# A change to a kernel

A Trainium2 kernel in raw Bass. Each change is traced through the code before it is run; then its result is given, and at the end why.

## The inputs

From the reference program:

~~~python
D_MODEL = 2048
BATCH = 1
SEQ = 256
DEPTH = 1
D_CONV = 512
N_CONV_GROUPS = 4
D_ATT = 1024
N_HEADS = 8
HEAD_DIM = 128
D_CFM = 512
N_CFM_GROUPS = 4
D_MIX = D_CONV + D_ATT + D_CFM
D_IN = 3 * D_CONV + 3 * D_ATT + 2 * D_CFM
SHORT_CONV_W = 3
CFM_CONV_W = 31
MOBA_BLOCK = 256
MOBA_TOPK = 3
Q_CHUNK = 64
N_GROUPS = 4
EXPERTS_PER_GROUP = 8
N_EXPERTS = N_GROUPS * EXPERTS_PER_GROUP
TOPK_IN_GROUP = 2
D_EXPERT = 512
ROW_BLOCK = 128
EPS = 1e-6
NEG = -1e30
kernel_name = 'hymba_parallel_conv_moba_conformer_hmoe'
_drawn_inputs = setup_inputs
def setup_inputs(seed: int = 0) -> dict:
    key = jax.random.key(seed)
    ks = jax.random.split(key, 20)
    L, D = DEPTH, D_MODEL
    def nrm(k, shape, scale):
        return jax.random.normal(k, shape, jnp.float32) * scale
    return {
        'x': nrm(ks[0], (BATCH, SEQ, D), 1.0),
        'norm1_g': 1.0 + nrm(ks[1], (L, D), 0.01),
        'w_in': nrm(ks[2], (L, D, D_IN), D ** -0.5),
        'conv_a_w': nrm(ks[3], (L, SHORT_CONV_W, D_CONV), SHORT_CONV_W ** -0.5),
        'conv_c_w': nrm(ks[4], (L, CFM_CONV_W, D_CFM), CFM_CONV_W ** -0.5),
        'conv_c_b': nrm(ks[5], (L, D_CFM), 0.01),
        'ln_c_g': 1.0 + nrm(ks[6], (L, D_CFM), 0.01),
        'ln_c_b': nrm(ks[7], (L, D_CFM), 0.01),
        'w_out': nrm(ks[8], (L, D_MIX, D), D_MIX ** -0.5),
        'norm2_g': 1.0 + nrm(ks[9], (L, D), 0.01),
        'router_g_w': nrm(ks[10], (L, D, N_GROUPS), D ** -0.5),
        'router_g_b': nrm(ks[11], (L, N_GROUPS), 0.01),
        'router_e_w': nrm(ks[12], (L, D, N_EXPERTS), D ** -0.5),
        'router_e_b': nrm(ks[13], (L, N_EXPERTS), 0.01),
        'w_gate': nrm(ks[14], (L, N_EXPERTS, D, D_EXPERT), D ** -0.5),
        'w_up': nrm(ks[15], (L, N_EXPERTS, D, D_EXPERT), D ** -0.5),
        'w_down': nrm(ks[16], (L, N_EXPERTS, D_EXPERT, D), D_EXPERT ** -0.5),
        'final_g': 1.0 + nrm(ks[17], (D,), 0.01),
    }
def setup_inputs(seed=0):
    import zlib
    import numpy as np
    out = dict(_drawn_inputs(seed))
    spreads = {}
    factors = {'norm1_g': 2.909,
     'conv_c_b': 3.441,
     'ln_c_g': 14.004,
     'ln_c_b': 49.054,
     'norm2_g': 3.218,
     'router_g_b': 8.883,
     'router_e_b': 19.693,
     'final_g': 180.779}
    for name, (base, spread) in spreads.items():
        noise = np.random.default_rng([zlib.crc32(name.encode()), seed]).standard_normal(out[name].shape)
        drawn = base * np.exp(spread * noise) if base else spread * noise
        out[name] = __import__('jax').numpy.asarray(drawn.astype(out[name].dtype))
    for name, factor in factors.items():
        out[name] = (out[name] * factor).astype(out[name].dtype)
    return out
~~~

## The kernel

This version passes the check below. Parts that the changes do not touch are left out, as marked.

~~~python
from contextlib import ExitStack
import concourse.bass as bass
from concourse import mybir
ALU = mybir.AluOpType
ACT = mybir.ActivationFunctionType
AX = mybir.AxisListType
F32 = mybir.dt.float32
F32R = mybir.dt.float32r
I32 = mybir.dt.int32
U32 = mybir.dt.uint32
P = 128
S = 256
T = S // P
D = 2048
C = D // P
NB = 512
# ... lines 17 to 20 left out
GROUPS, PER_GROUP = 4, 8
E = GROUPS * PER_GROUP
SLOTS = 2 * S
OVER = 3
# ... lines 25 to 31 left out
N_FIRST = len(FIRST_BLOCKS)
N_HALVES = N_HEADS // HALF_HEADS
OUT_BLOCK0 = N_FIRST + 3 * N_HALVES
MOE_BLOCK0 = OUT_BLOCK0 + D // NB
# ... lines 36 to 41 left out
def hybrid_moe_program(nc, a, out, y_sorted):
    with ExitStack() as ctx:
        def sb(name, shape, dt=F32):
            return ctx.enter_context(nc.sbuf_tensor(name, shape, dt))
        def sem(name):
            return ctx.enter_context(nc.semaphore(name))
        x_tok = sb("x_tok", [P, T, D])
# ... lines 49 to 53 left out
        ZC = S + TAPS_A - 1
        HCW = S + TAPS_C - 1
        Q0, K0, V0 = 0, HALF_HEADS * S, 2 * HALF_HEADS * S
        CV0 = V0 + T * NB
# ... lines 58 to 62 left out
        zone_u = sb("zone_u", [P, max(Z0 + J * ZC, (C + 1) * SLOTS)])
        def u3(at, a_, b_, pat="p (a b) -> p a b"):
            return zone_u[:, at:at + a_ * b_].rearrange(pat, a=a_)
        hT_hi, hT_lo = (z[:, :].rearrange("p (c s) -> p c s", c=C) for z in (h_hi, h_lo))
        h_tok = u3(0, T, D)
# ... lines 68 to 73 stand in the diff
        sqT = u3(HC0, J, S)
        hcT, zT = u3(HC0, J, HCW), u3(Z0, J, ZC)
        logits, probs = u3(HC0, 2, SOFT), u3(HC0 + 2 * SOFT, 2, SOFT)
        probsT = zone_u[:, HC0 + 4 * SOFT:HC0 + 5 * SOFT]
        x_sorted = u3(0, C, SLOTS)
        x_sorted_pad = zone_u[:, C * SLOTS:C * SLOTS + P]
        win_hi, win_lo = (z[:, 0:C * P].rearrange("p (c n) -> p c n", c=C) for z in (h_hi, h_lo))
# ... lines 81 to 86 stand in the diff
        rstdT = sb("rstdT", [P, S])
# ... lines 88 to 102 stand in the diff
        over = sb("over", [P, 4, E])
        row_of = sb("row_of", [P, E + OVER])
        ramp = sb("ramp", [P, E])
        iota_row = sb("iota_row", [P, SLOTS])
        iota_p = sb("iota_p", [P, 1])
        start_i = sb("start_i", [1, E + OVER + 1], I32)
        over_i = sb("over_i", [1, 2 * OVER], I32)
        row_i = sb("row_i", [P, E + OVER], I32)
        row_now = sb("row_now", [P, 1], I32)
        slot_i = sb("slot_i", [P, 2 * T], I32)
        with ExitStack() as mixers:
            y_hi, y_lo = (mixers.enter_context(nc.sbuf_tensor(n, [P, C * S], F32R)) for n in ("y_hi", "y_lo"))
        y_rows = sb("y_rows", [P, D])
        silu_g = sb("silu_g", [P, NB])
        hidden = sb("hidden", [P, NB])
        final_w = sb("final_w", [P, D])
        yT_hi, yT_lo = (z[:, :].rearrange("p (c s) -> p c s", c=C) for z in (y_hi, y_lo))
        h2_hi, h2_lo = (z[:, :].rearrange("p (t d) -> p t d", t=T) for z in (y_hi, y_lo))
        h2_hi_c, h2_lo_c = (z[:, :].rearrange("p (t k c) -> p t c k", t=T, c=C) for z in (y_hi, y_lo))
        bank = [ctx.enter_context(nc.psum_tensor(f"bank{i}", [P, NB], F32)) for i in range(8)]
        x_loaded = [sem(f"x_loaded{t}") for t in range(T)]
        par_loaded = sem("par_loaded")
        router_loaded = sem("router_loaded")
        w_loaded = [sem(f"w_loaded{m}") for m in range(STAGES)]
        hi_made = sem("hi_made")
        lo_made = sem("lo_made")
# ... lines 129 to 138 stand in the diff
        turned = sem("turned")
        turned_h2 = sem("turned_h2")
        h2_lo_made = sem("h2_lo_made")
# ... lines 142 to 156 left out
        h2_hi_made = sem("h2_hi_made")
# ... lines 158 to 176 left out
        mixed_added = sem("mixed_added")
# ... lines 178 to 188 left out
        tables_ready = sem("tables_ready")
# ... lines 190 to 197 left out
        store_started = sem("store_started")
        rows_free = sem("rows_free")
        fg_loaded = sem("fg_loaded")
# ... lines 201 to 209 stand in the diff
        NMAX, ESUM, ERCP = small[:, 8:12], small[:, 12:16], small[:, 16:20]
        GM, GS, GR, PGRP, KM4 = (col(20 + 2 * i, 2) for i in range(5))
        EM, ES, ER, Q1, Q2, KM8 = (col(30 + 2 * i, 2) for i in range(6))
        GATE1, GATE2, TOP = col(42, 2), col(44, 2), col(46, 2)
        SLOT = small[:, 48:52]
        KOV, NONE = small[:, 52:55], small[:, 55:58]
# ... lines 216 to 218 left out
        CM = C // STAGES
        def chunk(n):
            return n + 1
        def columns(w, c0):
            return [w[:, m * CM:(m + 1) * CM, bass.ds(c0, NB)] for m in range(STAGES)]
# ... lines 224 to 226 left out
        def load(sp, b, chunks):
            for m, src in enumerate(chunks):
                if not (isinstance(b, int) and b == 0):
                    sp.wait_ge(lo_made, chunk(4 * b + (m - 4)))
                dst = stage[m][:, :]
                if len(src.shape) == 3:
                    dst = dst.rearrange("p (c n) -> p c n", c=CM)
                sp.dma_start(dst, src).then_inc(w_loaded[m], 16)
        def split_hi(act, b, br, m):
            act.wait_ge(w_loaded[m], b * 16 + 16)
            if not (isinstance(b, int) and 4 * b + m < PARTS):
                act.wait_ge(used, chunk(4 * b + (m - PARTS)))
            nc.scalar.activation(w_hi[(br + m) % PARTS][:, :], stage[m][:, :], ACT.Copy).then_inc(hi_made, 1)
        def split_lo(dve, b, br, m):
            i = (br + m) % PARTS
            dve.wait_ge(hi_made, chunk(4 * b + m))
            nc.vector.tensor_tensor(w_lo[i][:, :], stage[m][:, :], w_hi[i][:, :].bitcast(F32),
                                    ALU.subtract).then_inc(lo_made, 1)
        def x_sorted_from(first):
            return zone_u[:, bass.ds(first, C * SLOTS)].rearrange("p (c n) -> p c n", c=C)[:, :, 0:P]
        def g_block(e):
            return e * 3 + (MOE_BLOCK0 - 1)
# ... lines 249 to 252 left out
        def _(sp):
            for t in range(T):
                sp.dma_start(x_tok[:, t, :], a["x"][0, t * P:(t + 1) * P, :]).then_inc(x_loaded[t], 16)
            for row, src in ((R_WA, a["conv_a_w"][0]), (R_WC, a["conv_c_w"][0]), (R_CB, a["conv_c_b"]),
                             (R_LG, a["ln_c_g"]), (R_LB, a["ln_c_b"])):
                sp.dma_start(par[row:row + src.shape[0], :], src).then_inc(par_loaded, 16)
            sp.dma_start(g1[:, :], a["norm1_g"][0].rearrange("(p c) -> p c", c=C)).then_inc(par_loaded, 16)
            for n, c0 in enumerate(FIRST_BLOCKS):
                load(sp, n, columns(w_in, c0))
                if n == 0:
# ... lines 263 to 270 stand in the diff
            for b in range(D // NB):
                load(sp, OUT_BLOCK0 + b, columns(w_out, b * NB))
            load(sp, MOE_BLOCK0, expert(0, 0))
            load(sp, MOE_BLOCK0 + 1, expert(1, 0))
            sp.wait_ge(sorted_done, C)
            sp.dma_start(final_w[:, :], a["final_g"].rearrange("(o d) -> o d", o=1).broadcast_to([P, D])).then_inc(fg_loaded, 16)
            with sp.Fori(1, E) as e:
                load(sp, g_block(e), expert(0, e))
                load(sp, g_block(e) + 1, expert(1, e))
                load(sp, g_block(e) + 2, expert(2, e - 1))
            load(sp, g_block(E), expert(2, E - 1))
            sp.wait_ge(tables_ready, 1)
            flag = sp.value_load(over_i[0:1, OVER:OVER + 1], min_val=0, max_val=E)
            with sp.If(flag > 0):
                with sp.Fori(E, E + OVER) as t:
                    e = sp.value_load(over_i[0:1, bass.ds(t - E, 1)], min_val=0, max_val=E - 1)
                    for which in range(3):
                        load(sp, over_block(t) + which, expert(which, e))
            for t in range(T):
                sp.wait_ge(fin_ready, t + 1)
                sp.dma_start(out[t * P:(t + 1) * P, :], x_tok[:, t, :]).then_inc(stored, 16)
            sp.wait_ge(stored, 16 * T)
        @block.gpsimd
        def _(pool):
            step = [0]
            def link(ins):
                step[0] += 1
# ... lines 298 to 303 stand in the diff
                               base=0, pattern=[[-1, P]], channel_multiplier=1).then_inc(consts, 1)
            pool.iota(bias_d[:, 0:P], pattern=[[1, P]], base=0, channel_multiplier=-1,
                      allow_small_or_imprecise_dtypes=True)
# ... lines 307 to 315 left out
            pool.iota(ramp[:, :], pattern=[[-1, E]], base=E, channel_multiplier=0,
                      allow_small_or_imprecise_dtypes=True).then_inc(consts, 1)
            pool.iota(iota_p[:, :], pattern=[[1, 1]], base=0, channel_multiplier=1,
# ... lines 319 to 324 stand in the diff
            def store_rows(t):
                pool.wait_ge(y_act, 2 * t + 4)
                pool.wait_ge(y_dve, 2 * t + 4)
                pool.wait_ge(row_ready, t + 1)
                pool.sem_inc(store_started, 1)
                pool.indirect_dma_start(
                    out=y_sorted, out_offset=bass.IndirectOffsetOnAxis(ap=row_now[:, 0:1], axis=0),
                    in_=y_rows[:, :], in_offset=None, bounds_check=SLOTS - 1, oob_is_err=False).then_inc(y_stored, 16)
                pool.wait_ge(y_stored, 16 * t + 16)
                pool.sem_inc(rows_free, 1)
            pool.wait_ge(tables_ready, 1)
            with pool.Fori(0, E) as e:
                store_rows(e)
            flag = pool.value_load(over_i[0:1, OVER:OVER + 1], min_val=0, max_val=E)
            with pool.If(flag > 0):
                with pool.Fori(E, E + OVER) as t:
                    store_rows(t)
            for t in range(T):
                for k in range(2):
                    pool.indirect_dma_start(
                        out=stage[k * T + t][:, :], out_offset=None, in_=y_sorted,
                        in_offset=bass.IndirectOffsetOnAxis(ap=slot_i[:, k * T + t:k * T + t + 1], axis=0),
                        bounds_check=SLOTS - 1, oob_is_err=True).then_inc(gathered[t], 16)
        @block.scalar
        def _(act):
            step = [0]
            def link(ins):
# ... lines 352 to 357 stand in the diff
            act.wait_ge(mean_sq, 1)
            nc.scalar.activation(RT_, MS, ACT.Sqrt).then_inc(root, 1)
            act.wait_ge(par_loaded, 16 * 6)
# ... lines 361 to 366 left out
            def split_block(b, br, between):
                split_hi(act, b, br, 0)
                split_hi(act, b, br, 1)
                between()
                split_hi(act, b, br, 2)
                split_hi(act, b, br, 3)
            def nothing():
# ... lines 374 to 389 left out
            for j in range(J):
                act.wait_ge(ln_centred, j + 1)
                nc.scalar.activation(sqT[:, j, :], cvT[:, j, :], ACT.Square).then_inc(ln_square, 1)
# ... lines 393 to 395 left out
            with act.Fori(0, N_HALVES) as f:
                b0 = f * 3 + N_FIRST
                def q_out():
                    act.wait_ge(used, chunk(4 * b0 + 3))
                    for j in range(J):
                        nc.scalar.activation(qT[:, j, :], bank[4 + j][:, 0:S], ACT.Copy, scale=float(P) ** -0.5).then_inc(proj_act, 1)
# ... lines 402 to 411 left out
                for h in range(HALF_HEADS):
                    b = h % 2
                    act.wait_ge(neg_max, f * HALF_HEADS + (h + 1))
                    for lo, hi, i in ((0, P, 0), (P, 3 * P, 1)):
                        nc.scalar.activation(probs[:, b, lo:hi], logits[:, b, lo:hi], ACT.Exp,
                                             bias=NMAX[:, 2 * b + i:2 * b + i + 1],
                                             accum_out=ESUM[:, 2 * b + i:2 * b + i + 1]).then_inc(exps, 1)
# ... lines 419 to 423 left out
            for m in range(3):
                split_hi(act, OUT_BLOCK0, OUT_BLOCK0 % 3, m)
            act.wait_ge(ln_eps, 1)
            nc.scalar.activation(rstdT[:, :], rstdT[:, :], ACT.Sqrt).then_inc(ln_root, 1)
            for j in range(J):
                act.wait_ge(ln_scaled, j + 1)
                nc.scalar.activation(cvT[:, j, :], cvT[:, j, :], ACT.Silu, bias=parT[:, j, R_LB:R_LB + 1],
                                     scale=parT[:, j, R_LG:R_LG + 1]).then_inc(ln_out, 1)
            for j in range(J):
# ... lines 433 to 447 stand in the diff
                for i in range(2):
                    nc.scalar.activation(h2T[:, 2 * k + i, :], bank[k % 4][:, i * S:(i + 1) * S], ACT.Copy,
                                         scale=g2[:, 2 * k + i:2 * k + i + 1]).then_inc(turned_act, 1)
            for t in range(T):
                act.wait_ge(h_ready, T + t + 1)
                act.wait_ge(used, chunk(4 * MOE_BLOCK0 - 1))
                nc.scalar.activation(h2_hi[:, t, :], h_tok[:, t, :], ACT.Copy).then_inc(h2_hi_made, 1)
# ... lines 455 to 457 left out
            nc.scalar.activation(r8[:, 1], r8[:, 0], ACT.Exp).then_inc(rt, 1)
# ... lines 459 to 464 left out
            def window(t):
                first = act.value_load(start_i[0:1, bass.ds(t, 1)], min_val=0, max_val=SLOTS)
# ... lines 467 to 469 left out
            def turn_out(t):
                act.wait_ge(hidden_turned, t + 1)
                nc.scalar.activation(hiddenT_hi, bank[2][:, :], ACT.Copy).then_inc(hidden_hi, 1)
            def rows_out(t, down_block):
                act.wait_ge(used, chunk(4 * down_block + 3))
                act.wait_ge(rows_free, t + 1)
# ... lines 476 to 482 stand in the diff
            b = MOE_BLOCK0
            split_hi(act, b, b % 3, 3)
            for m in range(2):
                split_hi(act, b + 1, (b + 1) % 3, m)
            act.wait_ge(used, chunk(4 * b + 3))
            silu_of(0)
            for m in range(2, 4):
                split_hi(act, b + 1, (b + 1) % 3, m)
            act.wait_ge(used, chunk(4 * b + 7))
            window(1)
            def expert_round(e, former_rows):
                b, br = g_block(e), (MOE_BLOCK0 + 2) % 3
                split_hi(act, b, br, 0)
                split_hi(act, b, br, 1)
                if former_rows:
                    rows_out(e - 2, b - 1)
                split_hi(act, b, br, 2)
                split_hi(act, b, br, 3)
                split_hi(act, b + 1, br + 1, 0)
                turn_out(e - 1)
                split_hi(act, b + 1, br + 1, 1)
                split_hi(act, b + 1, br + 1, 2)
                silu_of(e)
                split_hi(act, b + 1, br + 1, 3)
                split_hi(act, b + 2, br + 2, 0)
                split_hi(act, b + 2, br + 2, 1)
                split_hi(act, b + 2, br + 2, 2)
                window(e + 1)
                split_hi(act, b + 2, br + 2, 3)
# ... lines 512 to 524 stand in the diff
                    b, br = over_block(t), OVER_BLOCK0 % 3
                    for m in range(4):
                        split_hi(act, b, br, m)
                    for m in range(3):
                        split_hi(act, b + 1, br + 1, m)
                    silu_of(t)
                    split_hi(act, b + 1, br + 1, 3)
                    split_hi(act, b + 2, br + 2, 0)
                    split_hi(act, b + 2, br + 2, 1)
                    turn_out(t)
                    split_hi(act, b + 2, br + 2, 2)
                    window(t + 1)
# ... lines 537 to 546 stand in the diff
            step = [0]
            def link(ins):
                step[0] += 1
                ins.then_inc(dve_step, 1)
                dve.wait_ge(dve_step, step[0])
            V = nc.vector
            def rstd_of(n):
                dve.wait_ge(sum_sq, 2 * n)
                V.tensor_scalar(MS, SS, 1.0 / D, EPS, ALU.mult, ALU.add).then_inc(mean_sq, 1)
                dve.wait_ge(root, n)
                link(V.reciprocal(RSTD, RT_))
            rstd_of(1)
            for t in range(T):
                V.tensor_scalar(h_tok[:, t, :], x_tok[:, t, :], RSTD[:, t:t + 1], None, ALU.mult).then_inc(h_ready, 1)
# ... lines 561 to 570 left out
            def split_block(b, br, between=None):
                for m in range(4):
                    split_lo(dve, b, br, m)
                    if between is not None:
                        between(m)
            def gated(m):
# ... lines 577 to 583 left out
                for j in range(J):
                    V.tensor_scalar(cvT[:, j, :], hcT[:, j, 0:S], parT[:, j, R_WC:R_WC + 1],
                                    parT[:, j, R_CB:R_CB + 1], ALU.mult, ALU.add).then_inc(conv_tap, 1)
            def taps(first, last):
                with dve.Fori(first, last) as i:
                    for j in range(J):
                        dve.wait_ge(conv_tap, i * J + (j + 1 - J))
                        V.scalar_tensor_tensor(cvT[:, j, :], hcT[:, j, bass.ds(i, S)], parT[:, j, bass.ds(i + R_WC, 1)],
                                               cvT[:, j, :], ALU.mult, ALU.add).then_inc(conv_tap, 1)
# ... lines 593 to 621 left out
            V.engine_nop().then_inc(conv_done, 1)
# ... lines 623 to 627 left out
            for j in range(J):
                V.scalar_tensor_tensor(cvT[:, j, :], bank[4][:, 0:S], -1.0 / NB, cvT[:, j, :], ALU.mult,
                                       ALU.add).then_inc(ln_centred, 1)
            for j in range(J):
                dve.wait_ge(y_hi_made, j + 1)
                V.tensor_tensor(yT_lo[:, j, :], tmpT[:, j, :], yT_hi[:, j, :].bitcast(F32), ALU.subtract).then_inc(ya_ready, 1)
            dve.wait_ge(ln_var, 1)
            V.tensor_scalar(rstdT[:, :], bank[5][:, 0:S], 1.0 / NB, EPS, ALU.mult, ALU.add).then_inc(ln_eps, 1)
            dve.wait_ge(consts, CONSTS)
            with dve.Fori(0, N_HALVES) as f:
# ... lines 638 to 644 left out
                def out_lo(h):
                    dve.wait_ge(y_hi_made, f * HALF_HEADS + (J + h + 1))
                    at = bass.ds(f * HALF_HEADS + (J + h), 1)
                    V.tensor_tensor(yT_lo[:, at, :].rearrange("p a s -> p (a s)"), bank[3][:, 0:S],
                                    yT_hi[:, at, :].bitcast(F32).rearrange("p a s -> p (a s)"),
                                    ALU.subtract).then_inc(att_copied, 1)
# ... lines 651 to 672 left out
            for m in range(3):
                split_lo(dve, OUT_BLOCK0, OUT_BLOCK0 % 3, m)
# ... lines 675 to 678 left out
            for j in range(J):
                dve.wait_ge(y_hi_made, J + N_HEADS + j + 1)
                V.tensor_tensor(yT_lo[:, 3 * J + j, :], cvT[:, j, :], yT_hi[:, 3 * J + j, :].bitcast(F32),
                                ALU.subtract).then_inc(yc_ready, 1)
            split_lo(dve, OUT_BLOCK0, OUT_BLOCK0 % 3, 3)
            def add_mixed(b):
                dve.wait_ge(used, chunk(4 * (OUT_BLOCK0 + b) + 3))
                for t in range(T):
                    at = x_tok[:, t, b * NB:(b + 1) * NB]
                    V.tensor_tensor(at, at, bank[2 * b + t][:, :], ALU.add).then_inc(mixed_added, 1)
# ... lines 689 to 709 stand in the diff
            def spread(v, n):
                return v.unsqueeze(2).broadcast_to([P, T, n])
            link(V.tensor_reduce(GM, lgrp, AX.X, ALU.max))
            V.tensor_tensor(r4[:, 0], lgrp, spread(GM, GROUPS), ALU.subtract).then_inc(rt_in, 1)
            dve.wait_ge(rt, 1)
            link(V.tensor_reduce(GS, r4[:, 1], AX.X, ALU.add))
            link(V.reciprocal(GR, GS))
            link(V.tensor_tensor(r4[:, 1], r4[:, 1], spread(GR, GROUPS), ALU.mult))
            link(V.tensor_reduce(PGRP, r4[:, 1], AX.X, ALU.max))
            def first_max(dst, vals, top, key, km, n):
                link(V.tensor_tensor(key, vals, spread(top, n), ALU.is_equal))
                link(V.tensor_tensor(key, key, ramp[:, E - n:E].unsqueeze(1).broadcast_to([P, T, n]), ALU.mult))
                link(V.tensor_reduce(km, key, AX.X, ALU.max))
                link(V.tensor_tensor(dst, key, spread(km, n), ALU.is_equal))
            first_max(r4[:, 3], r4[:, 1], PGRP, r4[:, 2], KM4, GROUPS)
            for t in range(T):
                link(V.tensor_tensor(r32[:, 0, t, :].rearrange("p (g e) -> p g e", g=GROUPS),
                                     lg[:, t, GROUPS:].rearrange("p (g e) -> p g e", g=GROUPS),
                                     r4[:, 3, t, :].unsqueeze(2).broadcast_to([P, GROUPS, PER_GROUP]), ALU.mult))
                link(V.tensor_reduce(r8[:, 2, t, :], r32[:, 0, t, :].rearrange("p (g e) -> p e g", g=GROUPS), AX.X, ALU.add))
            link(V.tensor_reduce(EM, r8[:, 2], AX.X, ALU.max))
            V.tensor_tensor(r8[:, 0], r8[:, 2], spread(EM, PER_GROUP), ALU.subtract).then_inc(rt_in, 1)
            dve.wait_ge(rt, 2)
            link(V.tensor_reduce(ES, r8[:, 1], AX.X, ALU.add))
            link(V.reciprocal(ER, ES))
            link(V.tensor_tensor(r8[:, 1], r8[:, 1], spread(ER, PER_GROUP), ALU.mult))
            link(V.tensor_reduce(Q1, r8[:, 1], AX.X, ALU.max))
            first_max(r8[:, 3], r8[:, 1], Q1, r8[:, 2], KM8, PER_GROUP)
            link(V.scalar_tensor_tensor(r8[:, 1], r8[:, 3], -2.0, r8[:, 1], ALU.mult, ALU.add))
            link(V.tensor_reduce(Q2, r8[:, 1], AX.X, ALU.max))
            first_max(r8[:, 4], r8[:, 1], Q2, r8[:, 2], KM8, PER_GROUP)
            link(V.tensor_tensor(TOP, Q1, Q2, ALU.add))
# ... lines 742 to 746 left out
            for k in range(2):
                for t in range(T):
                    link(V.tensor_tensor(chosen[:, k, t, :].rearrange("p (g e) -> p g e", g=GROUPS),
# ... lines 750 to 755 stand in the diff
                link(V.tensor_tensor(r32[:, k], chosen[:, k], posv, ALU.mult))
                link(V.tensor_reduce(SLOT[:, k * T:(k + 1) * T], r32[:, k], AX.X, ALU.add))
            dve.wait_ge(consts, CONSTS + 1)
            for t in range(T):
                link(V.tensor_scalar(pick[:, t, :], iota_row[:, :], SLOT[:, t:t + 1], None, ALU.is_equal))
                V.scalar_tensor_tensor(pick[:, t, :], iota_row[:, :], SLOT[:, T + t:T + t + 1], pick[:, t, :].bitcast(F32), ALU.is_equal,
                                       ALU.add).then_inc(pick_ready, 1)
            link(V.tensor_copy(slot_i[:, :], SLOT))
            link(V.memset(starts[:, E + OVER:], 0.0))
# ... lines 765 to 796 stand in the diff
                first = dve.value_load(start_i[0:1, bass.ds(t, 1)], min_val=0, max_val=SLOTS)
                dve.wait_ge(win_hi_made, t + 1)
                V.tensor_tensor(win_lo, x_sorted_from(first), win_hi.bitcast(F32), ALU.subtract).then_inc(win_ready, 1)
# ... lines 800 to 802 left out
            def turn_out(t):
                dve.wait_ge(hidden_hi, t + 1)
                V.tensor_tensor(hiddenT_lo, bank[2][:, :], hiddenT_hi.bitcast(F32), ALU.subtract).then_inc(hiddenT_ready, 1)
            def rows_out(t, down_block):
                dve.wait_ge(used, chunk(4 * down_block + 3))
                dve.wait_ge(rows_free, t + 1)
# ... lines 809 to 819 stand in the diff
            def expert_round(e, former_rows):
                b, br = g_block(e), (MOE_BLOCK0 + 2) % 3
                split_lo(dve, b, br, 0)
                split_lo(dve, b, br, 1)
                if former_rows:
                    rows_out(e - 2, b - 1)
                split_lo(dve, b, br, 2)
                split_lo(dve, b, br, 3)
                split_lo(dve, b + 1, br + 1, 0)
                turn_out(e - 1)
                for m in range(1, 4):
                    split_lo(dve, b + 1, br + 1, m)
                for m in range(3):
                    split_lo(dve, b + 2, br + 2, m)
                window(e + 1)
                hidden_of(e)
                split_lo(dve, b + 2, br + 2, 3)
# ... lines 837 to 847 stand in the diff
            with dve.If(flag > 0):
                with dve.Fori(E, E + OVER) as t:
                    b, br = over_block(t), OVER_BLOCK0 % 3
                    split_block(b, br)
                    split_block(b + 1, br + 1)
                    dve.wait_ge(used, chunk(4 * b + 7))
                    hidden_of(t)
                    split_lo(dve, b + 2, br + 2, 0)
                    split_lo(dve, b + 2, br + 2, 1)
                    turn_out(t)
                    split_lo(dve, b + 2, br + 2, 2)
                    window(t + 1)
                    split_lo(dve, b + 2, br + 2, 3)
                    rows_out(t, b + 2)
            for t in range(T):
                dve.wait_ge(gathered[t], 32)
# ... lines 864 to 876 stand in the diff
        def _(pe):
            M = nc.tensor
            def turn_all(base, even):
                for k in range(C // 2):
# ... lines 881 to 887 left out
                    for i in range(2):
                        for t in range(T):
                            ins = M.transpose(bank[k % 4][:, i * S + t * P:i * S + (t + 1) * P],
                                              h_tok_c[:, t, 2 * k + i, :], ident[:, :])
# ... lines 892 to 897 left out
            pe.wait_ge(h_ready, T)
# ... lines 899 to 908 left out
            def channels(b, br, banks):
                for m in range(STAGES):
                    hi, lo = parts(b, br, m)
# ... lines 912 to 917 left out
            def rows(b, br, banks, left_hi, left_lo, before_chunk=None):
                for m in range(STAGES):
                    if before_chunk is not None:
                        before_chunk(m)
                    hi, lo = parts(b, br, m)
# ... lines 923 to 946 left out
            with pe.Fori(0, N_HALVES) as f:
# ... lines 948 to 952 left out
                def score(h):
                    if h >= 2:
                        pe.wait_ge(neg_max, g + (h - 1))
                    dst = bank[6 + h % 2]
                    M.matmul(dst[:, 0:P], qT[:, h, 0:P], kT[:, h, 0:P], start=True, stop=True)
                    M.matmul(dst[:, P:3 * P], qT[:, h, P:S], kT[:, h, :], start=True, stop=True).then_inc(scores, 1)
# ... lines 959 to 962 left out
                for h in range(HALF_HEADS):
# ... lines 964 to 973 left out
                    M.matmul(bank[3][:, 0:P], v_tok[:, 0, hd], probsT[:, 0:P], start=True, stop=True)
                    M.matmul(bank[3][:, P:S], v_tok[:, 0, hd], probsT[:, P:2 * P], start=True, stop=False)
                    M.matmul(bank[3][:, P:S], v_tok[:, 1, hd], probsT[:, 2 * P:3 * P], start=False, stop=True).then_inc(att_out, 1)
# ... lines 977 to 981 left out
            for i in range(D // NB):
                b = OUT_BLOCK0 + i
                rows(b, b % 3, bank[2 * i:2 * i + 2], yT_hi, yT_lo, yc_there if i == 0 else None)
            pe.wait_ge(mixed_added, 2 * (D // NB))
            pe.wait_ge(h_ready, 2 * T)
# ... lines 987 to 999 stand in the diff
            for t in range(T):
                ins = M.matmul(bank[5][0:E, 0:P], chosen[:, 2, t, :], ones[:, :], start=(t == 0), stop=(t == T - 1))
            ins.then_inc(cnt_done, 1)
            pe.wait_ge(cnt_copied, 1)
            for t in range(T):
                dst = bank[4][:, 128 + t * E:128 + (t + 1) * E]
                M.matmul(dst, before[:, :], chosen[:, 2, t, :], start=True, stop=False)
                for tt in range(t):
                    M.matmul(dst, ones[:, :], chosen[:, 2, tt, :], start=False, stop=False)
                M.matmul(dst, cntT, before[0:E, 0:E], start=False, stop=True)
            M.matmul(bank[4][:, 192:192 + E], cntT, before[0:E, 0:E], start=True, stop=True)
            for t in range(T):
                ins = M.matmul(bank[4][:, 224:224 + E], ones[:, :], chosen[:, 2, t, :], start=(t == 0), stop=(t == T - 1))
            ins.then_inc(pos_done, 1)
            pe.wait_ge(pick_ready, T)
            pe.wait_ge(h2_lo_made, T)
# ... lines 1016 to 1032 left out
            def down(t, b, br):
                pe.wait_ge(hiddenT_ready, t + 1)
                for j in range(J):
                    hi, lo = parts(b, br, j)
# ... lines 1037 to 1059 left out
            pe.wait_ge(tables_ready, 1)
# ... lines 1061 to 1086 left out
~~~

## The check

Each version is built for the chip and then run in the instruction-level simulator with its race detector on. The run must end, and the outputs must be finite and agree with the reference within bounds. A version can fail by a data race, a semaphore race, a deadlock, NaN or inf, wrong values, a read of memory that it has not written, or a refusal by the build. The simulator fills memory that was never written with NaN and refuses most reads of bytes that still belong to an earlier tile.

## Change 1, to the kernel above

~~~diff
--- before.py
+++ after.py
@@ -68,6 +68,8 @@
         h_tok_c = zone_u[:, 0:T * D].rearrange("p (t k c) -> p t c k", t=T, c=C)
         h2T = u3(T * D, C, S)
         par = zone_u[0:N_PAR, T * D:T * D + NB]
+        rg = zone_u[:, T * D + NB:T * D + NB + C * GROUPS]
+        re = zone_u[:, T * D + 2 * NB:T * D + 2 * NB + C * E]
         qT, kT = u3(Q0, HALF_HEADS, S), u3(K0, HALF_HEADS, S)
         v_tok = u3(V0, T, NB)
         cvT, tmpT = u3(CV0, J, S), u3(TMP0, J, S)
@@ -81,6 +83,7 @@
         hiddenT_hi, hiddenT_lo = (z[:, C * P:C * P + NB] for z in (h_hi, h_lo))
         pick = h_hi[:, C * P + NB:C * P + NB + T * SLOTS].rearrange("p (t n) -> p t n", t=T)
         ident = sb("ident", [P, P])
+        warm = sb("warm", [1, 1])
         ones = sb("ones", [P, P])
         before = sb("before", [P, P])
         bias_d = sb("bias_d", [P, 3 * P])
@@ -88,15 +91,15 @@
         parT = sb("parT", [P, J, N_PAR])
         g1 = sb("g1", [P, C])
         g2 = sb("g2", [P, C])
-        rg = sb("rg", [P, C * GROUPS])
-        re = sb("re", [P, C * E])
-        rbias = sb("rbias", [1, GROUPS + E])
+        rw = sb("rw", [P, C, GROUPS + E])
+        rbias = sb("rbias", [GROUPS + E, 1])
         small = sb("small", [P, 64])
         lg = sb("lg", [P, T, GROUPS + E])
         r4 = sb("r4", [P, 4, T, GROUPS])
         r8 = sb("r8", [P, 6, T, PER_GROUP])
         r32 = sb("r32", [P, 4, T, E])
         chosen = sb("chosen", [P, 3, T, E])
+        logitsT = zone_u[0:GROUPS + E, C * SLOTS + 2 * P:C * SLOTS + 2 * P + S]
         cntT = zone_u[0:E, C * SLOTS + P:C * SLOTS + 2 * P]
         starts = sb("starts", [P, E + OVER + 1])
         counts = sb("counts", [P, E + OVER])
@@ -129,10 +132,16 @@
         used = sem("used")
         consts = sem("consts")
         pads = sem("pads")
+        rw_ready = sem("rw_ready")
+        lt_done = sem("lt_done")
+        lt_copied = sem("lt_copied")
+        starts_ready = sem("starts_ready")
         pool_step = sem("pool_step")
         par_turned = sem("par_turned")
         par_ready = sem("par_ready")
         sum_sq = sem("sum_sq")
+        sq_made = sem("sq_made")
+        warm_set = sem("warm_set")
         mean_sq = sem("mean_sq")
         root = sem("root")
         h_ready = sem("h_ready")
@@ -201,9 +210,11 @@
         slot_ready = sem("slot_ready")
         gathered = [sem(f"gathered{t}") for t in range(T)]
         fin_ms = sem("fin_ms")
+        fin_added = sem("fin_added")
         fin_root = sem("fin_root")
         fin_ready = sem("fin_ready")
         stored = sem("stored")
+        sq_parts = sb("sq_parts", [P, T, D // NB])
         def col(i, n=1):
             return small[:, i:i + n]
         SS, MS, RT_, RSTD = col(0, 2), col(2, 2), col(4, 2), col(6, 2)
@@ -263,8 +274,8 @@
                     sp.dma_start(g2[:, :], a["norm2_g"][0].rearrange("(p c) -> p c", c=C)).then_inc(router_loaded, 16)
                     sp.dma_start(rg[:, :], a["router_g_w"][0].rearrange("(p c) g -> p (c g)", c=C)).then_inc(router_loaded, 16)
                     sp.dma_start(re[:, :], a["router_e_w"][0].rearrange("(p c) g -> p (c g)", c=C)).then_inc(router_loaded, 16)
-                    sp.dma_start(rbias[:, 0:GROUPS], a["router_g_b"]).then_inc(router_loaded, 16)
-                    sp.dma_start(rbias[:, GROUPS:], a["router_e_b"]).then_inc(router_loaded, 16)
+                    sp.dma_start(rbias[0:GROUPS, :], a["router_g_b"].rearrange("o g -> g o")).then_inc(router_loaded, 16)
+                    sp.dma_start(rbias[GROUPS:, :], a["router_e_b"].rearrange("o g -> g o")).then_inc(router_loaded, 16)
             with sp.Fori(0, N_HALVES) as f:
                 for m, c0 in enumerate((COL_Q, COL_K, COL_V)):
                     load(sp, f * 3 + (N_FIRST + m), columns(w_in, f * NB + c0))
@@ -298,6 +309,7 @@
                 ins.then_inc(pool_step, 1)
                 pool.wait_ge(pool_step, step[0])
             pool.sem_inc(rows_free, 1)
+            pool.memset(warm[:, :], 1.0).then_inc(warm_set, 1)
             pool.memset(ones[:, :], 1.0).then_inc(consts, 1)
             link(pool.memset(ident[:, :], 0.0))
             pool.affine_select(out=ident[:, :], in_=ident[:, :], compare_op=ALU.not_equal, fill=1.0,
@@ -319,6 +331,9 @@
                       allow_small_or_imprecise_dtypes=True).then_inc(consts, 1)
             pool.iota(iota_row[:, :], pattern=[[1, SLOTS]], base=0, channel_multiplier=0,
                       allow_small_or_imprecise_dtypes=True).then_inc(consts, 1)
+            pool.wait_ge(router_loaded, 16 * 5)
+            pool.tensor_copy(rw[:, :, 0:GROUPS], rg.rearrange("p (c g) -> p c g", c=C)).then_inc(rw_ready, 1)
+            pool.tensor_copy(rw[:, :, GROUPS:], re.rearrange("p (c g) -> p c g", c=C)).then_inc(rw_ready, 1)
             pool.wait_ge(turned, C // 2)
             pool.memset(zT[:, :, 0:TAPS_A - 1], 0.0).then_inc(pads, 1)
             pool.memset(hcT[:, :, 0:TAPS_C - 1], 0.0).then_inc(pads, 1)
@@ -352,6 +367,9 @@
                 step[0] += 1
                 ins.then_inc(act_step, 1)
                 act.wait_ge(act_step, step[0])
+            act.wait_ge(warm_set, 1)
+            nc.scalar.activation(warm[:, :], warm[:, :], ACT.Sqrt).then_inc(warm_set, 1)
+            act.wait_ge(warm_set, 2)
             for t in range(T):
                 act.wait_ge(x_loaded[t], 16)
                 nc.scalar.activation(h_tok[:, t, :], x_tok[:, t, :], ACT.Square, accum_out=SS[:, t:t + 1]).then_inc(sum_sq, 1)
@@ -433,15 +451,20 @@
                 act.wait_ge(ln_out, j + 1)
                 nc.scalar.activation(yT_hi[:, 3 * J + j, :], cvT[:, j, :], ACT.Copy).then_inc(y_hi_made, 1)
             split_hi(act, OUT_BLOCK0, OUT_BLOCK0 % 3, 3)
-            for b in range(OUT_BLOCK0 + 1, MOE_BLOCK0):
-                split_block(b, b % 3, nothing)
+            nc.scalar.activation(warm[:, :], warm[:, :], ACT.Sqrt)
+            def squares(b):
+                for t in range(T):
+                    act.wait_ge(mixed_added, 2 * b + t + 1)
+                    nc.scalar.activation(zone_u[:, (2 * b + t) * NB:(2 * b + t + 1) * NB], x_tok[:, t, b * NB:(b + 1) * NB],
+                                         ACT.Square, accum_out=sq_parts[:, t, b:b + 1]).then_inc(sq_made, 1)
+            for b in range(1, D // NB):
+                split_block(OUT_BLOCK0 + b, (OUT_BLOCK0 + b) % 3, (lambda: squares(b - 2)) if b > 1 else nothing)
+            for b in range(D // NB - 2, D // NB):
+                squares(b)
+            act.wait_ge(mean_sq, 2)
+            nc.scalar.activation(RT_, MS, ACT.Sqrt).then_inc(root, 1)
             for m in range(PARTS):
                 split_hi(act, MOE_BLOCK0, MOE_BLOCK0 % 3, m)
-            for t in range(T):
-                act.wait_ge(mixed_added, 2 * (D // NB) - T + t + 1)
-                nc.scalar.activation(zone_u[:, t * D:(t + 1) * D], x_tok[:, t, :], ACT.Square, accum_out=SS[:, t:t + 1]).then_inc(sum_sq, 1)
-            act.wait_ge(mean_sq, 2)
-            nc.scalar.activation(RT_, MS, ACT.Sqrt).then_inc(root, 1)
             act.wait_ge(router_loaded, 16 * 5)
             for k in range(1, C // 2, 2):
                 act.wait_ge(turned, C // 2 + k + 1)
@@ -476,7 +499,7 @@
                 for i in range(2):
                     nc.scalar.activation(y_rows[:, i * NB:(i + 1) * NB], bank[4 + i][:, :], ACT.Copy).then_inc(y_act, 1)
             act.sem_inc(y_act, 2)
-            act.wait_ge(tables_ready, 1)
+            act.wait_ge(starts_ready, 1)
             act.wait_ge(sorted_dve, C // 2)
             act.wait_ge(sorted_act, C // 2)
             window(0)
@@ -512,13 +535,14 @@
             expert_round(1, False)
             with act.Fori(2, E) as e:
                 expert_round(e, True)
+            split_hi(act, g_block(E), g_block(E) % 3, 0)
+            turn_out(E - 1)
             rows_out(E - 2, g_block(E) - 1)
-            for m in range(2):
-                split_hi(act, g_block(E), g_block(E) % 3, m)
-            turn_out(E - 1)
-            for m in range(2, 4):
+            for m in range(1, 4):
                 split_hi(act, g_block(E), g_block(E) % 3, m)
             rows_out(E - 1, g_block(E))
+            nc.scalar.activation(warm[:, :], warm[:, :], ACT.Sqrt)
+            act.wait_ge(tables_ready, 1)
             flag = act.value_load(over_i[0:1, OVER:OVER + 1], min_val=0, max_val=E)
             with act.If(flag > 0):
                 with act.Fori(E, E + OVER) as t:
@@ -537,10 +561,10 @@
                     split_hi(act, b + 2, br + 2, 3)
                     rows_out(t, b + 2)
             for t in range(T):
-                act.wait_ge(fin_ms, 2 * t + 1)
+                act.wait_ge(fin_added, t + 1)
                 nc.scalar.activation(zone_u[:, t * D:(t + 1) * D], x_tok[:, t, :], ACT.Square,
                                      accum_out=SS[:, t:t + 1]).then_inc(fin_root, 1)
-                act.wait_ge(fin_ms, 2 * t + 2)
+                act.wait_ge(fin_ms, t + 1)
                 nc.scalar.activation(RT_[:, t:t + 1], MS[:, t:t + 1], ACT.Sqrt).then_inc(fin_root, 1)
         @block.vector
         def _(dve):
@@ -689,21 +713,21 @@
             for b in range(1, D // NB):
                 split_block(OUT_BLOCK0 + b, (OUT_BLOCK0 + b) % 3, lambda m: add_mixed(b - 1) if m == 1 else None)
             add_mixed(D // NB - 1)
+            dve.wait_ge(sq_made, 2 * (D // NB))
+            V.tensor_reduce(SS, sq_parts[:, :, :], AX.X, ALU.add).then_inc(sum_sq, T)
+            rstd_of(2)
+            for t in range(T):
+                V.tensor_scalar(h_tok[:, t, :], x_tok[:, t, :], RSTD[:, t:t + 1], None, ALU.mult).then_inc(h_ready, 1)
             for m in range(PARTS):
                 split_lo(dve, MOE_BLOCK0, MOE_BLOCK0 % 3, m)
-            rstd_of(2)
-            for t in range(T):
-                V.tensor_scalar(h_tok[:, t, :], x_tok[:, t, :], RSTD[:, t:t + 1], None, ALU.mult).then_inc(h_ready, 1)
             dve.wait_ge(router_loaded, 16 * 5)
             for k in range(0, C // 2, 2):
                 dve.wait_ge(turned, C // 2 + k + 1)
                 for i in range(2):
                     V.tensor_scalar(h2T[:, 2 * k + i, :], bank[k % 4][:, i * S:(i + 1) * S],
                                     g2[:, 2 * k + i:2 * k + i + 1], None, ALU.mult).then_inc(turned_h2, 1)
-            for t in range(T):
-                dve.wait_ge(h2_hi_made, t + 1)
-                V.tensor_tensor(h2_lo[:, t, :], h_tok[:, t, :], h2_hi[:, t, :].bitcast(F32),
-                                ALU.subtract).then_inc(h2_lo_made, 1)
+            dve.wait_ge(lt_done, 1)
+            V.tensor_scalar(logitsT, bank[5][0:GROUPS + E, 0:S], rbias[:, 0:1], None, ALU.add).then_inc(lt_copied, 1)
             dve.wait_ge(routed, 1)
             link(V.tensor_copy(lg[:, :, :], bank[4][:, 0:T * (GROUPS + E)].rearrange("p (t n) -> p t n", t=T)))
             lgrp = lg[:, :, 0:GROUPS]
@@ -750,6 +774,10 @@
                                          r4[:, 3, t, :].unsqueeze(2).broadcast_to([P, GROUPS, PER_GROUP]),
                                          r8[:, 3 + k, t, :].unsqueeze(1).broadcast_to([P, GROUPS, PER_GROUP]), ALU.mult))
             V.tensor_tensor(chosen[:, 2], chosen[:, 0], chosen[:, 1], ALU.add).then_inc(chosen_ready, 1)
+            for t in range(T):
+                dve.wait_ge(h2_hi_made, t + 1)
+                V.tensor_tensor(h2_lo[:, t, :], h_tok[:, t, :], h2_hi[:, t, :].bitcast(F32),
+                                ALU.subtract).then_inc(h2_lo_made, 1)
             dve.wait_ge(pos_done, 1)
             posv = bank[4][:, 128:128 + T * E].rearrange("p (t e) -> p t e", t=T)
             for k in range(2):
@@ -765,32 +793,10 @@
             link(V.tensor_copy(starts[:, 0:E], bank[4][:, 192:192 + E]))
             link(V.tensor_copy(counts[:, 0:E], bank[4][:, 224:224 + E]))
             V.memset(x_sorted_pad, 0.0)
+            V.tensor_copy(start_i[:, 0:E], starts[0:1, 0:E]).then_inc(starts_ready, 1)
             for c in range(0, C, 2):
                 dve.wait_ge(sorted_done, c + 1)
                 V.tensor_scalar(x_sorted[:, c, :], bank[c % 4][:, :], g2[:, c:c + 1], None, ALU.mult).then_inc(sorted_dve, 1)
-            link(V.tensor_scalar(over[:, 0, :], counts[:, 0:E], float(P), None, ALU.is_gt))
-            link(V.tensor_tensor(over[:, 0, :], over[:, 0, :], ramp[:, :], ALU.mult))
-            link(V.tensor_scalar(over[:, 3, :], starts[:, 0:E], float(P), None, ALU.add))
-            for i in range(OVER):
-                link(V.tensor_reduce(KOV[:, i:i + 1], over[:, 0, :], AX.X, ALU.max))
-                link(V.tensor_scalar(over[:, 1, :], ramp[:, :], KOV[:, i:i + 1], None, ALU.is_equal))
-                link(V.tensor_tensor(over[:, 2, :], over[:, 1, :], over[:, 3, :], ALU.mult))
-                link(V.tensor_reduce(starts[:, E + i:E + i + 1], over[:, 2, :], AX.X, ALU.add))
-                link(V.tensor_tensor(over[:, 2, :], over[:, 1, :], counts[:, 0:E], ALU.mult))
-                link(V.tensor_reduce(counts[:, E + i:E + i + 1], over[:, 2, :], AX.X, ALU.add))
-                link(V.scalar_tensor_tensor(over[:, 0, :], over[:, 0, :], KOV[:, i:i + 1], over[:, 0, :],
-                                            ALU.is_lt, ALU.mult))
-            link(V.tensor_scalar(counts[:, E:], counts[:, E:], -float(P), None, ALU.add))
-            link(V.tensor_scalar(row_of[:, :], counts[:, :], iota_p[:, 0:1], float(4 * SLOTS), ALU.is_le, ALU.mult))
-            link(V.tensor_tensor(row_of[:, :], row_of[:, :], starts[:, 0:E + OVER], ALU.add))
-            link(V.tensor_scalar(row_of[:, :], row_of[:, :], iota_p[:, 0:1], None, ALU.add))
-            link(V.tensor_copy(row_i[:, :], row_of[:, :]))
-            link(V.tensor_copy(start_i[:, :], starts[0:1, :]))
-            link(V.tensor_scalar(NONE, KOV, -1.0, float(E), ALU.mult, ALU.add))
-            link(V.tensor_scalar(NONE, NONE, float(E - 1), None, ALU.min))
-            link(V.tensor_copy(over_i[:, 0:OVER], NONE[0:1, :]))
-            link(V.tensor_copy(over_i[:, OVER:2 * OVER], KOV[0:1, :]))
-            V.engine_nop().then_inc(tables_ready, 1)
             dve.wait_ge(sorted_act, C // 2)
             dve.wait_ge(sorted_dve, C // 2)
             def window(t):
@@ -809,11 +815,36 @@
                 V.tensor_copy(row_now[:, :], row_i[:, bass.ds(t, 1)]).then_inc(row_ready, 1)
                 for i in range(2, 4):
                     V.tensor_copy(y_rows[:, i * NB:(i + 1) * NB], bank[4 + i][:, :]).then_inc(y_dve, 1)
+            def make_tables():
+                link(V.tensor_scalar(over[:, 0, :], counts[:, 0:E], float(P), None, ALU.is_gt))
+                link(V.tensor_tensor(over[:, 0, :], over[:, 0, :], ramp[:, :], ALU.mult))
+                link(V.tensor_scalar(over[:, 3, :], starts[:, 0:E], float(P), None, ALU.add))
+                for i in range(OVER):
+                    link(V.tensor_reduce(KOV[:, i:i + 1], over[:, 0, :], AX.X, ALU.max))
+                    link(V.tensor_scalar(over[:, 1, :], ramp[:, :], KOV[:, i:i + 1], None, ALU.is_equal))
+                    link(V.tensor_tensor(over[:, 2, :], over[:, 1, :], over[:, 3, :], ALU.mult))
+                    link(V.tensor_reduce(starts[:, E + i:E + i + 1], over[:, 2, :], AX.X, ALU.add))
+                    link(V.tensor_tensor(over[:, 2, :], over[:, 1, :], counts[:, 0:E], ALU.mult))
+                    link(V.tensor_reduce(counts[:, E + i:E + i + 1], over[:, 2, :], AX.X, ALU.add))
+                    link(V.scalar_tensor_tensor(over[:, 0, :], over[:, 0, :], KOV[:, i:i + 1], over[:, 0, :],
+                                                ALU.is_lt, ALU.mult))
+                link(V.tensor_scalar(counts[:, E:], counts[:, E:], -float(P), None, ALU.add))
+                link(V.tensor_scalar(row_of[:, :], counts[:, :], iota_p[:, 0:1], float(4 * SLOTS), ALU.is_le, ALU.mult))
+                link(V.tensor_tensor(row_of[:, :], row_of[:, :], starts[:, 0:E + OVER], ALU.add))
+                link(V.tensor_scalar(row_of[:, :], row_of[:, :], iota_p[:, 0:1], None, ALU.add))
+                link(V.tensor_copy(row_i[:, :], row_of[:, :]))
+                V.tensor_copy(start_i[:, E:], starts[0:1, E:])
+                link(V.tensor_scalar(NONE, KOV, -1.0, float(E), ALU.mult, ALU.add))
+                link(V.tensor_scalar(NONE, NONE, float(E - 1), None, ALU.min))
+                link(V.tensor_copy(over_i[:, 0:OVER], NONE[0:1, :]))
+                link(V.tensor_copy(over_i[:, OVER:2 * OVER], KOV[0:1, :]))
+                V.engine_nop().then_inc(tables_ready, 1)
             dve.sem_inc(y_dve, 2)
             window(0)
             b = MOE_BLOCK0
             split_lo(dve, b, b % 3, 3)
             split_block(b + 1, (b + 1) % 3)
+            make_tables()
             dve.wait_ge(used, chunk(4 * b + 7))
             hidden_of(0)
             window(1)
@@ -837,11 +868,10 @@
             expert_round(1, False)
             with dve.Fori(2, E) as e:
                 expert_round(e, True)
+            split_lo(dve, g_block(E), g_block(E) % 3, 0)
+            turn_out(E - 1)
             rows_out(E - 2, g_block(E) - 1)
-            for m in range(2):
-                split_lo(dve, g_block(E), g_block(E) % 3, m)
-            turn_out(E - 1)
-            for m in range(2, 4):
+            for m in range(1, 4):
                 split_lo(dve, g_block(E), g_block(E) % 3, m)
             rows_out(E - 1, g_block(E))
             flag = dve.value_load(over_i[0:1, OVER:OVER + 1], min_val=0, max_val=E)
@@ -864,13 +894,13 @@
                 link(V.scalar_tensor_tensor(x_tok[:, t, :], stage[t][:, :], GATE1[:, t:t + 1],
                                             x_tok[:, t, :], ALU.mult, ALU.add))
                 V.scalar_tensor_tensor(x_tok[:, t, :], stage[T + t][:, :], GATE2[:, t:t + 1],
-                                       x_tok[:, t, :], ALU.mult, ALU.add).then_inc(fin_ms, 1)
+                                       x_tok[:, t, :], ALU.mult, ALU.add).then_inc(fin_added, 1)
+            dve.wait_ge(fg_loaded, 16)
+            for t in range(T):
                 dve.wait_ge(fin_root, 2 * t + 1)
                 V.tensor_scalar(MS[:, t:t + 1], SS[:, t:t + 1], 1.0 / D, EPS, ALU.mult, ALU.add).then_inc(fin_ms, 1)
                 dve.wait_ge(fin_root, 2 * t + 2)
                 link(V.reciprocal(RSTD[:, t:t + 1], RT_[:, t:t + 1]))
-                if t == 0:
-                    dve.wait_ge(fg_loaded, 16)
                 V.scalar_tensor_tensor(x_tok[:, t, :], x_tok[:, t, :], RSTD[:, t:t + 1], final_w[:, :],
                                        ALU.mult, ALU.mult).then_inc(fin_ready, 1)
         @block.tensor
@@ -987,13 +1017,14 @@
             turn_all(C // 2, turned_h2)
             pe.wait_ge(turned_h2, C // 2)
             pe.wait_ge(turned_act, C // 2 + C // 2)
+            pe.wait_ge(rw_ready, 2)
             W = GROUPS + E
-            for t in range(T):
-                for lo, n, w in ((0, GROUPS, rg), (GROUPS, E, re)):
-                    dst = bank[4][:, t * W + lo:t * W + lo + n]
-                    for c in range(C):
-                        M.matmul(dst, h2T[:, c, t * P:(t + 1) * P], w[:, c * n:(c + 1) * n], start=(c == 0), stop=False)
-                    ins = M.matmul(dst, ones[0:1, :], rbias[:, lo:lo + n], start=False, stop=True)
+            for c in range(C):
+                ins = M.matmul(bank[5][0:W, 0:S], rw[:, c, :], h2T[:, c, :], start=(c == 0), stop=(c == C - 1))
+            ins.then_inc(lt_done, 1)
+            pe.wait_ge(lt_copied, 1)
+            for t in range(T):
+                ins = M.transpose(bank[4][:, t * W:(t + 1) * W], logitsT[:, t * P:(t + 1) * P], ident[0:W, 0:W])
             ins.then_inc(routed, 1)
             pe.wait_ge(chosen_ready, 1)
             pe.wait_ge(consts, CONSTS)
~~~

### Trace

1. Hunks in order.
   - `rg`, `re` become views of `zone_u`; `warm`, `rw` [P,16,36], `rbias` [36,1] and `logitsT` (a view of `zone_u`) are new.
   - New semaphores: `rw_ready`, `lt_done`, `lt_copied`, `starts_ready`, `sq_made`, `warm_set`, `fin_added`.
   - `sq_parts` [P,2,4] is allocated after the semaphores.
   - SP: bias DMAs go to partitions.
   - Pool: `warm` memset, two copies into `rw`.
   - ACT: warm-up Sqrt; per-block `squares(b)`; second norm moved before the MOE splits; `starts_ready` replaces `tables_ready`; tail reordered; final norm uses `fin_added`.
   - DVE: reduction of `sq_parts`; `h_tok` moved earlier; `logitsT` made; `h2_lo` moved; `make_tables` moved; tail and final norm reordered.
   - PE: router product transposed through bank 5, then two transposes into bank 4.

2. Do `rg` and `re` collide? `T*D` = 4096, so `rg` is 4608..4672 and `re` is 5120..5632, past `par` (4096..4608) and past `h_tok`. Pool waits `router_loaded` for 16*5 (g2, rg, re, two biases: five DMAs) before copying, and its `pads` memsets come after the copies. Whether every writer of `tmpT` and `hcT` waits for `pads` lies in omitted lines; nothing printed shows a fault.

3. Is the new router legal? `rw[:, c, :]` is [128,36], `h2T[:, c, :]` is [128,256], the output is [36,256] in bank 5, 256 fp32 of the 512. Sixteen matmuls accumulate with start only at c=0. PE has waited `mixed_added` for 8, so bank 5 is drained. DVE reads it after `lt_done` and writes `logitsT` at 8448..8704; the zone ends at no less than 17*512 = 8704, and `cntT` ends at 8448. PE transposes after `lt_copied`, with `ident[0:W, 0:W]`. `rbias` is written by both bias DMAs and covered by the DVE wait of 80. This closes.

4. Do the semaphore counts hold? `sum_sq`: 2 from ACT, then `then_inc(sum_sq, T)` gives 4, and `rstd_of(2)` waits 4. The Trainium skill speaks of compute increments of 1; the printed text shows no refusal of 2 here, so a small doubt stays. `sq_made` reaches 8, awaited as 2*4. Final norm: `fin_added` 1, 2; `fin_ms` 1, 2; `fin_root` 1..4 as waited. These agree.

5. Can `squares` hang? At b=2 ACT calls `squares(0)`, needing `mixed_added` 1 and 2. DVE adds block 0 inside block 1 after m=1, whose hi parts ACT issued already. At b=3 it calls `squares(1)`, added in block 2. Then `squares(2)` and `squares(3)` follow after all hi parts of the block are issued. The scratch is `zone_u` 0..4096; `cvT` and `v_tok` were last read before `mixed_added` 1, since output block 0 uses what was made from them. No hang.

6. Is the moved `h2_lo` early enough? PE waits `h2_lo_made` for T after `pick_ready`, and DVE makes it before the wait on `pos_done`, which PE reaches without needing it. `h_tok` is not overwritten until `sorted_done`. Closed.

7. `make_tables`: windows 0 and 1 read only `start_i` 0..1, written before `starts_ready`. ACT reads `over_i` after its own new wait for `tables_ready`; Pool, SP and PE keep theirs. Closed.

8. Where does `sq_parts` live? `y_hi` and `y_lo` are entered in `mixers`, whose `with` block ends at once, so their bytes are given back: 16*256*4 = 16384 bytes each, 32768 together. Allocations on the outer context that follow are `y_rows` (8192), `silu_g` (2048), `hidden` (2048), `final_w` (8192): 20480 bytes. The language's context managers deallocate on exit, so these four reuse that area by design; the wait `sp.wait_ge(sorted_done, C)` before the load of `final_w` fits this. `sq_parts = sb("sq_parts", ...)` comes next, through the same `ctx`. With bytes taken in order, it starts at 20480, which is 4096 bytes into `y_lo`: fp32 elements 1024..1031.

9. Is `y_lo` still live there when `sq_parts` is written? `yT_lo` is [c, s] with s = 256, so element 1024 is chunk 4, tokens 0..7, the low part of head 0. PE reads it in `rows(b, b % 3, bank[2 * i:2 * i + 2], yT_hi, yT_lo, ...)` for every output block i = 0..3. The printed signature passes `left_lo` over all chunks.
   ACT first writes `sq_parts[:, t, 0:1]` in `squares(0)`, between m=1 and m=2 of output block 2, after `mixed_added` 1. That wait covers only PE's block 0; the `used` waits in the splits bound only reuse of the three weight parts, so chunk group m=1 of block 2, whose hi part has just been issued, may be read before or after this write.

10. Does some wait order it? Just after m=1 ACT has waited `used` for chunk 4b+1-3 = 4b-2, the third group of block 1. PE's block 2 group m=1, holding chunks 4..7, comes later than that count. `mixed_added` 2 likewise says nothing of block 2. Conversely, PE waits only for lo parts, which depend on hi parts issued before `squares(0)`. So the ACT accumulator write and the PE read of `yT_lo[:, 4, 0:8]` are unordered. The `sq_parts[:, 1, 0:1]` write lands at element 1028, tokens 4 in the same head.

11. What follows later? Block 3's hi parts come after `squares(0)`, so its matmul finds a sum of squares where a small residue stood: a fault too, behind the race. The early writes are lost to nobody, since DVE stores `h2_lo` over these bytes only after the reduction has read them.

12. Weighing: the certain fault is the new name `sq_parts` placed in the returned bytes of `y_lo` while the output projection still reads them. It is unordered in block 2 and wrong in block 3; the race detector should meet the block 2 pair first. The unseen allocator could place 32 bytes elsewhere, and the increment of 2 is a lesser doubt. The forecast is a data race.

Verdict before the run: it fails with a data race (chance of passing: 14 in 100).

### Result

The version failed with a data race.

~~~text
RaceCondition: Single-core race (core 0)
WRITE(zone_u) without proper synchronization with prior op READ(zone_u) which is Pool instruction #20, but this WRITE is only synchronized with Pool instructions through #14.
Prior Instruction I-509 :  PL TensorCopy out=[dt.float32@rw_set+4:[[576, 128], [36, 16], [1, 32]]] in=[dt.float32@zone_u_set+5120:[[8704, 128], [1, 512]]]  update:S[rw_ready]++1
Current Instruction I-512 :  PL Memset out=[dt.float32@zone_u_set+5120:[[8704, 128], [286, 4], [1, 30]]] mode=Const constant=0  update:S[pads]++1
~~~

## Trying a fix

The message pairs two Pool instructions. I-509, Pool #20, copies `re` (`zone_u` 5120, 512 elements) into `rw`; I-512 clears the first 30 columns of each 286-column row of `hcT`, also from 5120. That memset is synchronized only through Pool #14. Change 1 put `re` there, and step 2 took issue order for completion: `rw_ready` is raised, but Pool never waits for it. Pool is to wait for 2 before either `pads` memset. The other early reuse of bytes is `sq_parts`, found in steps 8 to 10: it lies in the released bytes of `y_lo`, still read by PE. Allocating it beside `chosen`, before `mixers`, separates the two without an extra wait.

~~~diff
--- before.py
+++ after.py
@@ -100,4 +100,5 @@
         r32 = sb("r32", [P, 4, T, E])
         chosen = sb("chosen", [P, 3, T, E])
+        sq_parts = sb("sq_parts", [P, T, D // NB])
         logitsT = zone_u[0:GROUPS + E, C * SLOTS + 2 * P:C * SLOTS + 2 * P + S]
         cntT = zone_u[0:E, C * SLOTS + P:C * SLOTS + 2 * P]
@@ -215,5 +216,4 @@
         fin_ready = sem("fin_ready")
         stored = sem("stored")
-        sq_parts = sb("sq_parts", [P, T, D // NB])
         def col(i, n=1):
             return small[:, i:i + n]
@@ -335,4 +335,5 @@
             pool.tensor_copy(rw[:, :, 0:GROUPS], rg.rearrange("p (c g) -> p c g", c=C)).then_inc(rw_ready, 1)
             pool.tensor_copy(rw[:, :, GROUPS:], re.rearrange("p (c g) -> p c g", c=C)).then_inc(rw_ready, 1)
+            pool.wait_ge(rw_ready, 2)
             pool.wait_ge(turned, C // 2)
             pool.memset(zT[:, :, 0:TAPS_A - 1], 0.0).then_inc(pads, 1)
~~~

Both copies increment `rw_ready` ahead of the new wait, so it reaches 2 and cannot block for good; the memsets then follow the finished reads. `sq_parts` adds 32 bytes per partition before `mixers`, less than the 140 saved by the narrower `rbias`. A remaining risk is a left-out writer of `tmpT` that does not wait for `pads` and meets the read of `rg`, or an ordering fault in the later moved tables. A pass is more likely than not. Chance of passing: 76 in 100.

The patched version passed the check.

The run confirms that with the patch no pair is reported and the counts close; the patched version was not run on a chip. The wait orders the reported pair, at the price that neither `pads` memset can overlap the copies; on a chip that pair was likely harmless, so there this line likely changes no result. That every left-out writer of `tmpT` is ordered rests on the passing run, since those lines are not printed. Moving `sq_parts` was not tested alone. "it lies in the released bytes of `y_lo`" is likely, not proven: no run printed an address.

## Why change 1 failed

Order on the Pool queue does not count as synchronisation, by the message itself: a Pool write over bytes that an earlier Pool instruction reads needs a wait that shows the read complete, or an explicit drain. The count `turned` comes from PE and does not cover the copies. Before the change `rg` and `re` were tensors of their own and these copies did not exist, so the memsets had no such read behind them.

On a chip this pair is likely harmless (not run): both operands start at partition 0 over 128 partitions, so each core overwrites only partitions it read itself, and the Trainium skill's page "GPSIMD Engine Reference" says a core begins the next instruction once its share of the former is done. The checker objects.

The trace in hindsight. The outcome was reached by a wrong cause: the trace blamed `sq_parts`, the message names two Pool instructions. Step 2 is false: "nothing printed shows a fault". It placed `re` at 5120..5632 and noted the memsets after the copies, but took issue order as enough. Step 12 is false: "the race detector should meet the block 2 pair first"; it met the Pool pair. The same step calls the `sq_parts` fault certain, which the printed code does not show. Steps 8 to 10 recount correctly (20480 - 16384 = 4096 bytes, element 1024, chunk 4), but rest on an address order not printed, so that second fault is likely, not shown by a run. The patched version lacks it, since `sq_parts` is allocated before `mixers`. Its passing settles step 4's doubt: `then_inc(sum_sq, T)` is accepted.

To carry over. When a buffer becomes a view of a shared zone, compare its columns with each later write, those on the same Pool queue included, and look between them for a wait that shows the read complete, or an explicit drain. A wait on another engine's count does not order the pair for the checker unless that engine had waited for the reader, directly or through another engine's count, before raising it.
